# A change to a kernel

A Trainium2 kernel in Tile for eight cores. Each change is traced through the code before it is run; then its result is given, and at the end why.

## The inputs

From the reference program:

~~~python
D_MODEL = 1024
BATCH = 1
SEQ = 512
DEPTH = 1
PLE_DIM = 256
D_FF = 2816
GM_HEADS = 4
GM_HEAD_DIM = 128
GM_WIDTH = GM_HEADS * GM_HEAD_DIM
GM_CHUNK = 128
DN_HEADS = 4
DN_HEAD_DIM = 128
DN_WIDTH = DN_HEADS * DN_HEAD_DIM
DN_CHUNK = 64
N_DIR = 2
CONV_WIDTH = 5
MIX_WIDTH = GM_WIDTH + DN_WIDTH
EPS = 1e-6
SPLITS = (GM_WIDTH, 2 * GM_WIDTH, 2 * GM_WIDTH + 3 * DN_WIDTH, 2 * GM_WIDTH + 4 * DN_WIDTH,
          2 * GM_WIDTH + 4 * DN_WIDTH + N_DIR * DN_HEADS)
IN_COLS = 2 * GM_WIDTH + 4 * DN_WIDTH + 2 * N_DIR * DN_HEADS
kernel_name = 'hybrid_gmlp_gdn_macaron_encoder'
_drawn_inputs = setup_float32
def setup_float32(seed: int = 0) -> dict:
    key = jax.random.key(0)
    ks = jax.random.split(key, 32)
    f32 = jnp.float32
    L = DEPTH
    def nrm(i, shape, scale):
        return jax.random.normal(ks[i], shape, f32) * scale
    def gain(i, shape):
        return 1.0 + nrm(i, shape, 0.05)
    x = nrm(0, (BATCH, SEQ, D_MODEL), 1.0)
    p = nrm(1, (DEPTH, BATCH, SEQ, PLE_DIM), 1.0)
    a_log = jnp.log(jax.random.uniform(ks[13], (L, N_DIR, DN_HEADS), f32, 1.0, 16.0))
    dt = jnp.exp(jax.random.uniform(ks[14], (L, N_DIR, DN_HEADS), f32, math.log(1e-3), math.log(1e-1)))
    dt_bias = dt + jnp.log(-jnp.expm1(-dt))
    return {
        'x': x,
        'p': p,
        'ffn1_norm': gain(2, (L, D_MODEL)),
        'ffn1_w_gate': nrm(3, (L, D_MODEL, D_FF), D_MODEL ** -0.5),
        'ffn1_w_up': nrm(4, (L, D_MODEL, D_FF), D_MODEL ** -0.5),
        'ffn1_w_down': nrm(5, (L, D_FF, D_MODEL), D_FF ** -0.5),
        'mix_norm': gain(6, (L, D_MODEL)),
        'w_in': nrm(7, (L, D_MODEL, IN_COLS), D_MODEL ** -0.5),
        'gm_ln_g': gain(8, (L, GM_HEADS, GM_HEAD_DIM)),
        'gm_ln_b': nrm(9, (L, GM_HEADS, GM_HEAD_DIM), 0.02),
        'gm_ws': nrm(10, (L, GM_HEADS, GM_CHUNK, GM_CHUNK), GM_CHUNK ** -0.5),
        'gm_bs': 1.0 + nrm(11, (L, GM_HEADS, GM_CHUNK), 0.1),
        'dn_conv_w': nrm(12, (L, CONV_WIDTH, 3 * DN_WIDTH), CONV_WIDTH ** -0.5),
        'dn_a_log': a_log,
        'dn_dt_bias': dt_bias,
        'dn_out_norm': gain(15, (L, DN_HEAD_DIM)),
        'w_out': nrm(16, (L, MIX_WIDTH, D_MODEL), MIX_WIDTH ** -0.5),
        'ffn2_norm': gain(17, (L, D_MODEL)),
        'ffn2_w_gate': nrm(18, (L, D_MODEL, D_FF), D_MODEL ** -0.5),
        'ffn2_w_up': nrm(19, (L, D_MODEL, D_FF), D_MODEL ** -0.5),
        'ffn2_w_down': nrm(20, (L, D_FF, D_MODEL), D_FF ** -0.5),
        'ple_proj': nrm(21, (L, PLE_DIM, D_MODEL), PLE_DIM ** -0.5),
        'ple_norm': gain(22, (L, D_MODEL)),
        'ple_gate_norm': gain(23, (L, D_MODEL)),
        'ple_gate_w': nrm(24, (L, D_MODEL, D_MODEL), D_MODEL ** -0.5),
        'ple_gate_b': nrm(25, (L, D_MODEL), 0.02),
        'final_norm': gain(26, (D_MODEL,)),
    }
def setup_float32(seed=0):
    import zlib
    import numpy as np
    out = dict(_drawn_inputs(seed))
    spreads = {}
    factors = {'gm_ln_g': 3.47,
     'gm_ln_b': 8.0,
     'dn_out_norm': 3.674,
     'ffn2_norm': 3.811,
     'ple_norm': 10.168,
     'ple_gate_norm': 25.493,
     'ple_gate_b': 60.864}
    for name, (base, spread) in spreads.items():
        noise = np.random.default_rng([zlib.crc32(name.encode()), seed]).standard_normal(out[name].shape)
        drawn = base * np.exp(spread * noise) if base else spread * noise
        out[name] = __import__('jax').numpy.asarray(drawn.astype(out[name].dtype))
    for name, factor in factors.items():
        out[name] = (out[name] * factor).astype(out[name].dtype)
    return out
def setup_inputs():
    return {k: jnp.asarray(v).astype(jnp.bfloat16) for k, v in setup_float32(0).items()}
~~~

## The kernel

This version passes the check below. Parts that the changes do not touch are left out, as marked.

~~~python
import ml_dtypes
import numpy as np
import concourse.bass as bass
from concourse import mybir
AF = mybir.ActivationFunctionType
OP = mybir.AluOpType
BF = mybir.dt.bfloat16
F32 = mybir.dt.float32
I32 = mybir.dt.int32
GROUPS = [list(range(8))]
EPS = 1e-6
RB_MAGIC = 1597463007.0
def input_shard_spec():
    head = ("core_a", "core_b")
# ... lines 15 to 34 left out
        before = (i[:, None] <= i[None, :]) if d == 0 else (i[:, None] >= i[None, :])
        strict = before & (i[:, None] != i[None, :])
        slots = [np.where(before, 0.0, -1e30), np.where(strict, 0.0, -1e30)]
        for hf in range(2):
            slots.append(before[hf * 64 + p64, :].astype(np.float64))
        for hf in range(2):
# ... lines 41 to 53 left out
        bts.append(np.concatenate(slots, axis=1))
# ... lines 55 to 62 left out
def kernel(tc, ins, outs):
    nc = tc.nc
    pid = nc.partition_id()
    head = pid // 2
# ... lines 67 to 72 left out
    tabc = nc.inline_tensor(cf_np, name="tabc")
    def after(dep, on):
        tc.add_manual_dep(
            dep.ins, on.ins.name,
            mybir.DependencyInfo(mybir.DependencyClass.Sync, mybir.DependencyReason.DATA),
            reason="order",
        )
    with tc.sbuf_pool(name="sb", bufs=1) as pool, tc.psum_pool(name="ps", bufs=8) as pp:
        cur = [pool]
        def T(name, shape, dt=BF, tag=None, bufs=None, pl=None):
            kw = {}
            if tag:
                kw = dict(tag=tag, bufs=bufs or 1)
            return (pl or cur[-1]).tile(shape, dt, name=name, **kw)
        def open_pool(name):
            cm = tc.tile_pool(name=name, bufs=1, reuse_waits="tile")
            cur.append(cm.__enter__())
            return cm
        def close_pool(cm):
            cur.pop()
            cm.__exit__(None, None, None)
        def PS(name, dt=F32):
            return pp.tile([128, 512 if dt == F32 else 1024], dt, name=name, tag="bank")
        V, S, G, PE, SY = nc.vector, nc.scalar, nc.gpsimd, nc.tensor, nc.sync
        every0 = [T(f"every0_{i}", [128, 8, 4, 64]) for i in range(2)]
        every1 = [T(f"every1_{i}", [128, 8, 4, 64]) for i in range(2)]
        every2 = every0
        gall = T("gall", [128, 8, 1, 16])
        PIECES = ((0, 4), (4, 2), (6, 2))
        rs1 = [T(f"rs1_{i}", [128, 8, n, 64]) for i, (_, n) in enumerate(PIECES)]
        rs2 = rs1
        yrecv = T("yrecv", [128, 8, 2, 64])
        shared = [*[t[:] for t in every0], *[t[:] for t in every1], gall[:], yrecv[:], *[t[:] for t in rs1]]
        with tc.collective(replica_groups=GROUPS, shared_outs=shared, sems=16) as cc, \
# ... lines 107 to 116 left out
            xown = T("xown", [64, 1024])
            SY.dma_start(out=xown[:], in_=ins["x"][0])
            identt = T("identt", [128, 128])
# ... lines 120 to 127 stand in the diff
            def load_ffn(g_, u_, d_, which):
                r = []
                if g_ is not None:
                    r.append(SY.dma_start(out=g_[:], in_=ins[f"ffn{which}_w_gate"][0].rearrange("(k p) c -> p k c", p=128)))
                r.append(SY.dma_start(out=u_[:], in_=ins[f"ffn{which}_w_up"][0].rearrange("(k p) c -> p k c", p=128)))
                wd = ins[f"ffn{which}_w_down"][0]
                r.append(SY.dma_start(out=d_[:, 0:2, :], in_=wd[0:256, :].rearrange("(k p) c -> p k c", p=128)))
                r.append(SY.dma_start(out=d_[0:96, 2, :], in_=wd[256:352, :]))
                return r
            ones = T("ones", [128, 128])
            V.memset(ones[:], 1.0)
# ... lines 139 to 141 left out
            V.memset(epst[:], EPS)
            nhalf = T("nhalf", [128, 4], F32)
            V.memset(nhalf[:], -0.5)
            halfid = T("halfid", [128, 128])
            V.tensor_scalar(halfid[:], ident, 0.5, None, OP.mult)
            LNEXP, EXPTANH, SILU, GELU = "natural_log_exp_and_others", "exp_and_others", "silu_and_others", "gelu_apprx_tanh_and_others"
            table = S.preload_act_table_set
            def newton(v, n, name, iters=2):
                y0 = T(name + "_y0", [128, n], I32)
                V.tensor_scalar(y0[:], v.bitcast(I32), -0.5, RB_MAGIC, OP.mult, OP.add)
# ... lines 152 to 155 left out
                for it in range(iters):
                    t = T(f"{name}_t{it}", [128, n], F32)
                    yn = T(f"{name}_y{it + 1}", [128, n], F32)
                    if n == 1:
                        V.tensor_scalar(t[:], y, y, hv[:], OP.mult, OP.mult)
                        V.tensor_scalar(yn[:], t[:], 1.5, y, OP.add, OP.mult)
# ... lines 162 to 167 left out
            def rsqrt_act(src, n, scale, name):
                l = T(name + "_l", [128, n], F32)
                S.activation(l[:], src, AF.Ln, bias=epst[:], scale=scale)
                y = T(name + "_y", [128, n], F32)
                S.activation(y[:], l[:], AF.Exp, scale=-0.5)
                return y[:]
            def norm_T(parts, gcol, tag, out, before=None, wait=None, dest=None):
# ... lines 175 to 177 left out
                def sums(d0, n):
                    for k in range(d0, d0 + n):
                        PE.matmul(pn[:, 0:64], ones[:], sq[:, k, :], start=k == 0, stop=k == 7)
                for i, (hp, d0, n) in enumerate(parts):
# ... lines 182 to 187 left out
                    S.activation(sq[:, d0:d0 + n, :].rearrange("p k t -> p (k t)"), hp, AF.Square)
# ... lines 189 to 194 left out
                G.tensor_tensor(out[:, 6:8, :], hg[:, 6:8, :], y.unsqueeze(1).to_broadcast([128, 2, 64]), OP.mult)
# ... lines 196 to 199 left out
                if dest:
                    gather(dest[1][:], out[:, 4:8, :])
                return r
# ... lines 203 to 209 stand in the diff
                    cs = slice(d0 * 64, (d0 + n) * 64)
                    S.activation(hi[:, cs], hp, AF.Copy)
# ... lines 212 to 224 stand in the diff
            for dm in load_ffn(None, w1u, w1d, 1):
                after(dm, n0op)
            cols_r = T("cols_r", [40, 128])
            SY.dma_start(out=cols_r[0:8, :], in_=ins["mix_norm"][0].rearrange("(k p) -> k p", p=128))
            SY.dma_start(out=cols_r[8:16, :], in_=ins["ffn2_norm"][0].rearrange("(k p) -> k p", p=128))
            SY.dma_start(out=cols_r[16:24, :], in_=ins["ple_gate_norm"][0].rearrange("(k p) -> k p", p=128))
            SY.dma_start(out=cols_r[24:25, :], in_=ins["dn_out_norm"][0:1, :])
            for i in range(3):
                SY.dma_start(out=cols_r[25 + 5 * i:30 + 5 * i, :], in_=ins["dn_conv_w"][0, :, bass.ds(head * 128 + 512 * i, 128)])
            sc = T("sc", [128, 16])
            SY.dma_start(out=sc[:, 0:8], in_=ins["dn_a_log"][:, :, :].rearrange("o a b -> o (a b)").partition_broadcast(128).rearrange("p o d -> p (o d)"))
            SY.dma_start(out=sc[:, 8:16], in_=ins["dn_dt_bias"][:, :, :].rearrange("o a b -> o (a b)").partition_broadcast(128).rearrange("p o d -> p (o d)"))
            wi = ins["w_in"][0].rearrange("(k p) c -> p k c", p=128)
            wab16 = T("wab16", [128, 8, 16])
            SY.dma_start(out=wab16[:], in_=wi[:, :, 3072:3088])
            wz = T("wz", [128, 5, 8, 128])
            for j, off in enumerate((1536, 1024, 2048)):
                SY.dma_start(out=wz[:, j, :, :], in_=wi[:, :, bass.ds(head * 128 + off, 128)])
            tb = T("tb", [128, NB])
# ... lines 244 to 267 stand in the diff
            scf = T("scf", [128, 16], F32)
            ea = T("ea", [128, 8], F32)
# ... lines 270 to 272 left out
            idq = T("idq", [128, 4, 128])
            idc = T("idc", [128, 4, 64])
            def setup1():
                pc = PS("pc", BF)
                PE.transpose(pc[:, 0:40], cols_r[:], ident[0:40, 0:40])
                V.tensor_copy(colv[:], pc[:, 0:40])
                G.tensor_copy(idq[:], ident.unsqueeze(1).to_broadcast([128, 4, 128]))
                for hf in range(2):
                    hs = slice(hf * 64, (hf + 1) * 64)
                    G.tensor_copy(idc[hs, :, :], ident[hs, hs].unsqueeze(1).to_broadcast([64, 4, 64]))
                for j in range(15):
                    V.tensor_scalar(diag[:, j, :], ident, colv[:, 25 + j:26 + j], None, OP.mult)
                V.tensor_copy(scf[:], sc[:])
                for j in range(3):
                    G.memset(zp[j][:, 0:2], 0.0)
                    G.memset(zp[j][:, 514:516], 0.0)
                G.memset(ysend[:, :, 1, :], 0.0)
# ... lines 290 to 315 stand in the diff
                    if dk not in pds:
# ... lines 317 to 335 stand in the diff
                for r in range(8):
                    PE.matmul(pr[:, o:o + n * 64], halfid[:], recv[piece][:, r, :, :].rearrange("p a b -> p (a b)"),
                              start=False, stop=r == 7, skip_group_check=True)
            def reduce_norm(recv, prs, gcol, tag, out, wrhs, nw2, dest):
                parts = [(prs[0][:, 0:256], 0, 4), (prs[1][:, 0:256], 4, 4)]
                norm_T(parts, gcol, tag, out, lambda i: reduce_piece(recv, prs, i),
# ... lines 342 to 348 stand in the diff
            wout, plew, gw = T("wout", [128, 8, 1024]), T("plew", [128, 2, 1024]), T("gw", [128, 8, 1024])
# ... lines 350 to 355 stand in the diff
                          start=dk % 4 == 0, stop=False, skip_group_check=True)
            S.activation(ea[:], scf[:, 0:8], AF.Exp)
            n1 = T("n1", [128, 8, 64])
            h1p = reduce_norm(rs1, pr1, mixg, "m", n1, None, 0, every1)
            pw = PS("pw", BF)
            PE.transpose(pw[:, 0:128], ws_r[:], ident)
            pab = PS("pab")
            for hf in range(2):
                for k in range(8):
                    PE.matmul(pab[hf * 64:(hf + 1) * 64, 0:16], n1[:, k, :], wab16[:, k, :], start=k == 0, stop=k == 7)
            ab = T("ab", [128, 16], F32)
            V.tensor_tensor(ab[:, 0:8], pab[:, 0:8], scf[:, 8:16], OP.add)
# ... lines 368 to 375 left out
            V.scalar_tensor_tensor(sp[:], ab[:], 0.0, lab[:], OP.max, OP.add)
# ... lines 377 to 381 left out
            V.tensor_tensor(ghl[64:128, 0, :], gv16[64:128, :], ghl[64:128, 0, :], OP.subtract)
            gather(gall[:], ghl[:])
# ... lines 384 to 399 stand in the diff
                if j not in pz:
                    pz[j] = [PS(f"pz{j}a"), PS(f"pz{j}b")]
                for k in ks:
                    for hf in range(2):
                        PE.matmul(pz[j][hf][:, 0:256], wz[:, j, k, :], every1[k // 4][:, 4 * hf:4 * hf + 4, k % 4, :], start=k == 0, stop=k == 7)
            def zevac(j):
                r = V.tensor_copy(zp[j][:, 2:258], pz[j][0][:, 0:256])
                S.activation(zp[j][:, 258:514], pz[j][1][:, 0:256], AF.Copy)
                return r
            rows, pcv = [None] * 3, [None] * 3
            def conv(j, cs):
# ... lines 411 to 417 left out
            def silu2(j):
                rows[j] = T(f"rows{j}", [128, 4, 128])
                tw = T("tw", [128, 512], F32, tag="tw", bufs=2)
                S.activation(tw[:], pcv[j][:], AF.Tanh, scale=0.5)
                V.scalar_tensor_tensor(rows[j][:].rearrange("p c d -> p (c d)"), tw[:], 1.0, pcv[j][:], OP.add, OP.mult)
            def l2(r, nm):
                ss = l2_acts(r, nm)
                return l2_rest(r, nm, ss)
            def l2_acts(r, nm):
                jk = T("l2j" + nm, [128, 128], F32)
                ss = T("l2r" + nm, [128, 4], F32)
                for c in (2, 3):
                    S.activation(jk[:], r[:, c, :], AF.Square, accum_out=ss[:, c:c + 1])
                return ss
            def l2_rest(r, nm, ss):
                sq = T("l2s" + nm, [128, 2, 128], F32)
                V.tensor_tensor(sq[:], r[:, 0:2, :], r[:, 0:2, :], OP.mult)
                V.tensor_reduce(ss[:, 0:2], sq[:], mybir.AxisListType.X, OP.add)
                v = T("l2v" + nm, [128, 4], F32)
                V.tensor_scalar(ss[:], ss[:], 4 * EPS, None, OP.add)
                G.tensor_tensor(v[:], ss[:], nhalf[:], OP.pow)
                return v[:]
            def b4(col4):
                return col4.unsqueeze(2).to_broadcast([128, 4, 128])
            def scale4(out, in_, col4):
                for c in range(4):
                    V.tensor_scalar(out[:, c, :], in_[:, c, :], col4[:, c:c + 1], None, OP.mult)
# ... lines 445 to 458 left out
            for hf in range(2):
                gh = gs[:, 0, :].rearrange("p (c h) -> p h c", h=2)[:, hf, :]
                bh = gs[:, 1, :].rearrange("p (c h) -> p h c", h=2)[:, hf, :]
                for slot, (lhs, rhs) in enumerate(((Mh[hf], gh), (ones[:], gh), (Eh[hf], bh))):
                    PE.matmul(pgc[:, slot * 4:slot * 4 + 4], lhs, rhs, start=hf == 0 and slot == 0, stop=hf == 1, skip_group_check=True)
# ... lines 464 to 469 left out
            V.tensor_tensor(E5[:, 3, :], E5[:, 0, :], E5[:, 2, :], OP.add)
# ... lines 471 to 475 left out
            def decay(withb, slot, nm):
                pe = PS(nm)
                mask = tb[:, slot * 128:(slot + 1) * 128].unsqueeze(1).to_broadcast([128, 4, 128])
                PE.matmul(pe[:].rearrange("p (c m) -> p c m", c=4), ident, mask, start=True, stop=False, skip_group_check=True)
                for c in range(4):
                    o = pe[:, c * 128:(c + 1) * 128]
                    for hf in range(2):
                        PE.matmul(o, gb[:, 2 * c + hf, :], Mh[hf], start=False, stop=hf == 1 and not withb, skip_group_check=True)
                    if withb:
                        for hf in range(2):
                            PE.matmul(o, gb[:, 8 + 2 * c + hf, :], Eh[hf], start=False, stop=hf == 1, skip_group_check=True)
# ... lines 487 to 490 left out
            conv(0, range(4))
            pe2 = decay(True, 1, "e2")
            silu2(0)
            krow = rows[0]
            rk = l2(krow, "k")
# ... lines 496 to 501 stand in the diff
            nkb, kdc = T("nkb", [128, 4], F32), T("kdc", [128, 4], F32)
            V.scalar_tensor_tensor(nkb[:], rk, -1.0, beG, OP.mult, OP.mult)
            V.tensor_tensor(kdc[:], rk, ekd, OP.mult)
            DTc = T("DTc", [128, 4, 64])
            for hf in range(2):
                G.tensor_copy(DTc[hf * 64:(hf + 1) * 64, :, :], DTb[hf * 64:(hf + 1) * 64, :, hf * 64:(hf + 1) * 64])
            kd, R = T("kd", [128, 4, 128]), T("R", [128, 4, 256])
            G.tensor_tensor(kd[:], krow[:], b4(kdc[:]), OP.mult)
            G.tensor_tensor(R[:, :, 128:256], krow[:], b4(nkb[:]), OP.mult)
            DT7 = T("DT7", [128, 4, 128])
            G.tensor_tensor(DT7[:], DTb[:], tb[:, 768:896].unsqueeze(1).to_broadcast([128, 4, 128]), OP.mult)
# ... lines 513 to 516 left out
            S.activation(knT[:], pk[:], AF.Copy)
            pdb = PS("pdb", BF)
            for c in range(4):
                for hf in range(2):
                    ps_, pe_ = hf * 64, hf * 64 + 64
                    PE.transpose(pdb[ps_:pe_, 512 + c * 64:512 + (c + 1) * 64], DTc[ps_:pe_, c, :], ident[ps_:pe_, ps_:pe_])
            def lev(l):
                return tb[:, 896 + l * 64:896 + (l + 1) * 64].unsqueeze(1).to_broadcast([128, 4, 64])
            D1, D2, D0 = T("D1", [128, 4, 64]), T("D2", [128, 4, 64]), T("D0", [128, 4, 64])
            V.scalar_tensor_tensor(D2[:], DTc[:], -1.0, lev(1), OP.mult, OP.mult)
            V.scalar_tensor_tensor(D1[:], DTc[:], -1.0, lev(0), OP.mult, OP.mult)
# ... lines 528 to 533 stand in the diff
                for k in range(8):
                    PE.matmul(pv[:, c * 128:(c + 1) * 128], n2h[:, k, 2 * c:2 * c + 2, :].rearrange("p s t -> p (s t)"), wz[:, 3, k, :], start=k == 0, stop=k == 7)
            f_pv(0)
# ... lines 537 to 546 left out
            V.tensor_tensor(XY1[:, 0], XY1[:, 0], idc[:], OP.add)
            V.tensor_tensor(NTl[2][:], pkc3, D2[:], OP.mult)
            V.tensor_tensor(XY1[:, 1], pkc3, D1[:], OP.mult)
            V.tensor_tensor(XY1[:, 1], XY1[:, 1], idc[:], OP.add)
            V.scalar_tensor_tensor(NT[:], pkc3, -1.0, DTc[:], OP.mult, OP.mult)
            f_pv(1)
            conv(2, range(4))
            for l in range(3, 7):
                G.tensor_tensor(NTl[l][:], NT[:], lev(l - 1), OP.mult)
# ... lines 556 to 561 left out
            rqs, rqe = T("rqs", [128, 4], F32), T("rqe", [128, 4], F32)
# ... lines 563 to 576 left out
            def f_gl():
# ... lines 578 to 580 left out
                V.scalar_tensor_tensor(gl12[:, 0:1], gl[:, 1:2], fcol, gl12[:, 2:3], OP.mult, OP.add)
                V.scalar_tensor_tensor(gl12[:, 1:2], gl[:, 2:3], fcol, gl12[:, 3:4], OP.mult, OP.add)
# ... lines 583 to 589 left out
            def f_d7():
                for c in range(4):
                    PE.transpose(pdb[:, c * 128:(c + 1) * 128], DT7[:, c, :], ident)
                S.activation(D7[:].rearrange("p c m -> p (c m)"), pdb[:, 0:512], AF.Copy)
            def f_n7():
                V.scalar_tensor_tensor(N7[:], bank("pkk")[:].rearrange("p (c m) -> p c m", c=4), -1.0, D7[:], OP.mult, OP.mult)
            def f_stats():
# ... lines 597 to 600 left out
                V.tensor_scalar(lr[:], mv[:, :, 1], EPS, None, OP.add)
                G.tensor_tensor(lr[:], lr[:], nhalf[:, 0:2], OP.pow)
            def f_ln():
                for c in range(2):
                    V.tensor_scalar(vt[:, c, :], gv[:, c * 128:(c + 1) * 128], mv[:, c, 0:1], lr[:, c:c + 1], OP.subtract, OP.mult)
                G.tensor_tensor(vt[:], vt[:], lng[:].unsqueeze(1).to_broadcast([128, 2, 128]), OP.mult)
                G.tensor_tensor(vln[:], vt[:], lnb_[:].unsqueeze(1).to_broadcast([128, 2, 128]), OP.add)
            def f_puu(ks):
                for k in ks:
                    PE.matmul(bank("puu")[:, 0:256], wz[:, 4, k, :], n2h[:, k, :, :], start=k == 0, stop=k == 7)
            def f_kd():
                V.tensor_scalar(kdf[:], kd[:], fcol, None, OP.mult)
# ... lines 613 to 621 stand in the diff
                V.tensor_tensor(rqe[:], rqs[:], eG, OP.mult)
            def zevac_s(j):
                for hf in range(2):
                    S.activation(zp[j][:, 2 + 256 * hf:258 + 256 * hf], pz[j][hf][:, 0:256], AF.Copy)
            def f_pq():
                for c in range(4):
                    PE.matmul(bank("pq")[:, c * 128:(c + 1) * 128], rows[1][:, c, :], dQ[:, c, :], start=True, stop=True)
                S.activation(qnT[:], bank("pq")[:], AF.Copy)
# ... lines 630 to 634 left out
            def z1(*ks):
                return lambda: zproj(1, ks)
            def call(f, *a):
# ... lines 638 to 651 stand in the diff
            for l in range(2, 7):
                P = [None, None]
                p2s = [None, None]
                for s_ in range(2):
                    p1 = PS(f"inv_p{l}{s_}")
                    for i, c in enumerate(CH[s_]):
# ... lines 658 to 666 stand in the diff
                    p2 = p2s[s_]
# ... lines 668 to 683 stand in the diff
                pZ = PS(f"pZ{s_}")
                PE.matmul(pZ[:, 0:256], ident, idq[:, 0:2, :].rearrange("p c m -> p (c m)"), start=True, stop=False, skip_group_check=True)
                for i, c in enumerate(CH[s_]):
                    for hs in hvs:
                        os_ = slice(64 - hs.start, 128 - hs.start)
                        PE.matmul(pZ[os_, i * 128 + hs.start:i * 128 + hs.stop], N7[hs, c, os_], XY[s_][hs, 1, i, :], start=False, stop=True, skip_group_check=True)
                for i, c in enumerate(CH[s_]):
                    for hs in hvs:
                        PE.matmul(pt[hs, i * 256:(i + 1) * 256], XY[s_][hs, 1, i, :], R[hs, c, :], start=True, stop=True)
                tR, ZT = tRs[s_], ZTs[s_] = T(f"tR{s_}", [128, 2, 256]), T(f"ZT{s_}", [128, 2, 128])
                if s_ == 0:
                    V.tensor_copy(ZT[:].rearrange("p c m -> p (c m)"), pZ[:, 0:256])
                    S.activation(tR[:].rearrange("p c d -> p (c d)"), pt[:], AF.Copy)
# ... lines 697 to 703 stand in the diff
                for i in range(2):
                    PE.matmul(pu[:, i * 256:(i + 1) * 256], ZTs[s_][:, i, :], tRs[s_][:, i, :], start=True, stop=True)
                if s_ == 0:
# ... lines 707 to 714 stand in the diff
            def nwc(c):
                return un[where[c][0]][:, where[c][1], 1, :]
            pst = PS("pst")
            PE.matmul(pst[:, 0:128], kdf[:, 0, :], uc(0), start=True, stop=False)
            PE.matmul(pst[:, 0:128], kdb[:, 3, :], uc(3), start=False, stop=True)
            s1 = T("s1", [128, 128])
            S.activation(s1[:], pst[:, 0:128], AF.Copy)
            pA = PS("pA")
            AT = T("AT", [128, 2, 128])
            for i, (cf_, cb_) in enumerate(((1, 2), (2, 1))):
                o = pA[:, i * 128:(i + 1) * 128]
                PE.matmul(o, nwc(cf_), kdf[:, cf_, :], start=True, stop=False)
                PE.matmul(o, nwc(cb_), kdb[:, cb_, :], start=False, stop=True)
            for i in range(2):
                V.scalar_tensor_tensor(AT[:, i, :], identf, gl12[:, i:i + 1], pA[:, i * 128:(i + 1) * 128], OP.mult, OP.add)
            S.activation(gu[:], bank("puu")[:, 0:256], AF.Gelu_apprx_tanh)
            f_pqk()
            def step(nm, i, s_in, cf_, cb_):
                ps_ = PS(nm)
                o = ps_[:, 0:128]
                PE.matmul(o, kdf[:, cf_, :], uc(cf_), start=True, stop=False)
                PE.matmul(o, kdb[:, cb_, :], uc(cb_), start=False, stop=False)
                PE.matmul(o, AT[:, i, :], s_in[:], start=False, stop=True)
# ... lines 738 to 750 stand in the diff
                PE.matmul(psv[:, cs], vln[:, c, :], wsT[:], start=True, stop=False)
                PE.matmul(psv[:, cs], onerow[:], bs_r[:], start=False, stop=True)
            V.tensor_scalar(QF[:].rearrange("p c m -> p (c m)"), pQ[:, 128:512], fcol, None, OP.mult)
            s3 = step("st3", 1, s2, 2, 1)
            V.tensor_scalar(QB[:].rearrange("p c m -> p (c m)"), pQ[:, 0:384], bcol, None, OP.mult)
            poi, poo = PS("poi"), PS("poo")
            for c in (1, 2):
                cs = slice((c - 1) * 128, c * 128)
                PE.matmul(poi[:, cs], uc(c), QKT[:, c, :], start=True, stop=False)
                PE.matmul(poi[:, cs], (s1 if c == 1 else s2)[:], QF[:, c - 1, :], start=False, stop=False)
                PE.matmul(poi[:, cs], (s2 if c == 1 else s1)[:], QB[:, c, :], start=False, stop=True)
            for i, c in enumerate((0, 3)):
# ... lines 763 to 765 left out
            V.tensor_tensor(ysend[:, bass.ds(dirn * 4, 4), 1, :], gu[:].rearrange("p (s t) -> p s t", s=4),
                            psv[:, 0:256].rearrange("p (s t) -> p s t", s=4), OP.mult)
            V.tensor_copy(ysend[:, 2:6, 0, :], poi[:, 0:256].rearrange("p (s t) -> p s t", s=4))
            S.activation(ysend[:].rearrange("p (c e) j t -> p c e j t", e=2)[:, 0:4:3, :, 0, :],
                         poo[:, 0:256].rearrange("p (c e t) -> p c e t", c=2, e=2), AF.Copy)
            table(LNEXP)
# ... lines 772 to 777 stand in the diff
            late.append(SY.dma_start(out=plew[:], in_=ins["ple_proj"][0].rearrange("(k p) c -> p k c", p=128)))
            late.append(SY.dma_start(out=gw[:], in_=ins["ple_gate_w"][0].rearrange("(k p) c -> p k c", p=128)))
            for tl, nm in ((plen, ins["ple_norm"][0:1, :]), (fin, ins["final_norm"].rearrange("(o d) -> o d", o=1))):
                for hf in range(2):
                    late.append(SY.dma_start(out=tl[hf * 64:(hf + 1) * 64, :],
                                 in_=nm[:, hf * 512:(hf + 1) * 512].partition_broadcast(64).rearrange("p o d -> p (o d)")))
            late.append(SY.dma_start(out=gb_r[:], in_=ins["ple_gate_b"][:, :]))
            pp_ = PS("ppT", BF)
            for k in range(2):
                PE.transpose(pp_[:, k * 64:(k + 1) * 64], pown[:, k * 128:(k + 1) * 128], ident[0:64, 0:64])
            pT = T("pT", [128, 2, 64])
            V.tensor_copy(pT[:].rearrange("p k t -> p (k t)"), pp_[:, 0:128])
            ph = [PS("pha"), PS("phb")]
            for i in range(2):
                PE.matmul(ph[i][:, 0:256], ident, h1hi[:, i * 256:(i + 1) * 256], start=True, stop=False, skip_group_check=True)
                PE.matmul(ph[i][:, 0:256], ident, h1lo[:, i * 256:(i + 1) * 256], start=False, stop=False, skip_group_check=True)
# ... lines 794 to 797 left out
            warm(h1hi[:], 3, "y")
            yr = yrecv[:].rearrange("p (h e) j t -> p h e j t", e=2)
            osum = T("osum", [128, 4, 64], F32)
            V.tensor_tensor(osum[:], yr[:, :, 0, 0, :], yr[:, :, 1, 0, :], OP.add)
            ygm = T("ygm", [128, 4, 64])
            V.tensor_tensor(ygm[:], yr[:, :, 0, 1, :], yr[:, :, 1, 1, :], OP.add)
            osq = T("osq", [128, 4, 64])
            S.activation(osq[:], osum[:], AF.Square)
            oog = T("oog", [128, 256], F32)
            V.tensor_tensor(oog[:], osum[:].rearrange("p h t -> p (h t)"), og[:], OP.mult)
            pos = PS("pos")
            PE.matmul(pos[:, 0:256], ones[:], osq[:].rearrange("p h t -> p (h t)"), start=True, stop=True)
# ... lines 810 to 812 left out
            def wo(part, i):
                for dk in range(4 * i, 4 * i + 4):
                    for kt in range(4 * part, 4 * part + 4):
                        rhs = ygm[:, kt, :] if kt < 4 else ydn[:, kt - 4, :]
                        PE.matmul(ph[i][:, dk % 4 * 64:(dk % 4 + 1) * 64], wout[:, kt, dk * 128:(dk + 1) * 128], rhs,
                                  start=False, stop=kt == 7, skip_group_check=True)
            wo(0, 0)
            wo(0, 1)
            n2 = T("n2", [128, 8, 64])
            php = [(ph[0][:, 0:256], 0, 4), (ph[1][:, 0:256], 4, 4)]
# ... lines 823 to 829 stand in the diff
            PE.matmul(pes[:, 0:1], cf[:, 128:256], es[:], start=True, stop=True)
            ev, er = T("er_v", [128, 1], F32), T("er_y", [128, 1], F32)
            V.tensor_scalar(ev[:], pes[:, 0:1], 1.0 / 1024, EPS, OP.mult, OP.add)
            G.tensor_tensor(er[:], ev[:], nhalf[:, 0:1], OP.pow)
# ... lines 834 to 840 stand in the diff
                PE.matmul(pr2[i][:, 0:256], ident, h2lo[:, i * 256:(i + 1) * 256], start=False, stop=False, skip_group_check=True)
            n3 = T("n3", [128, 8, 64])
            h3p = reduce_norm(rs2, pr2, pleg, "p", n3, h2hi[:], 4, None)
            table(EXPTANH)
# ... lines 845 to 852 left out
            def resid(i):
                for q in (2 * i, 2 * i + 1):
                    for j, part in enumerate((h3hi, h3lo)):
                        for hf in range(2):
                            dk = hf * 4 + q
                            PE.matmul(ph3[i][hf * 64:(hf + 1) * 64, q % 2 * 128:(q % 2 + 1) * 128], part[:, dk * 64:(dk + 1) * 64], ident, start=j == 0, stop=j == 1)
# ... lines 859 to 865 left out
            for i in range(2):
                S.activation(th[:, i, :], pgt[i][:, 0:256], AF.Tanh, scale=0.5)
                V.scalar_tensor_tensor(h4[:, i, :], th[:, i, :], 1.0, eh[:, i * 256:(i + 1) * 256], OP.add, OP.mult)
                V.tensor_tensor(h4[:, i, :], h4[:, i, :], ph3[i][:, 0:256], OP.add)
            for i in range(2):
                S.activation(fj[:, i, :], h4[:, i, :], AF.Square, accum_out=fs[:, i:i + 1])
                PE.matmul(pfr[:, 0:1], cf[:, 128:256], fs[:, i:i + 1], start=i == 0, stop=i == 1)
# ... lines 873 to 889 left out
~~~

## The check

Each version is built for the chip and then run in the instruction-level simulator with its race detector on. The run must end, and the outputs must be finite and agree with the reference within bounds. A version can fail by a data race, a semaphore race, a deadlock, NaN or inf, wrong values, a read of memory that it has not written, or a refusal by the build. The simulator fills memory that was never written with NaN and refuses most reads of bytes that still belong to an earlier tile. Tile gives a tile its slot at its first write; tiles of one tag take their slots in the order in which the code first writes them, while other ready work may be reordered; a deadlock over slots is found when the kernel is built.

## Change 1, to the kernel above

~~~diff
--- before.py
+++ after.py
@@ -120,8 +120,9 @@
             S.dma_start(out=identt[:], in_=tabi[:, :])
             ident = identt[:]
             c0_r = T("c0_r", [8, 128])
-            S.dma_start(out=c0_r[:], in_=ins["ffn1_norm"][0].rearrange("(k p) -> k p", p=128))
+            SY.dma_start(out=c0_r[:], in_=ins["ffn1_norm"][0].rearrange("(k p) -> k p", p=128))
             p1 = open_pool("p1")
+            p1pool = cur[-1]
             w1g, w1u, w1d = T("w1g", [128, 8, 352]), T("w1u", [128, 8, 352]), T("w1d", [128, 3, 1024])
             cur.append(pool)
             SY.dma_start(out=w1g[:], in_=ins["ffn1_w_gate"][0].rearrange("(k p) c -> p k c", p=128))
@@ -203,7 +204,7 @@
             def warm(rhs, n, tag):
                 pwm = PS("warm" + tag)
                 for i in range(n):
-                    PE.matmul(pwm[:], ones[:], rhs, start=True, stop=True)
+                    PE.matmul(pwm[:, 0:rhs.shape[-1]], ones[:], rhs, start=True, stop=True)
             def hilo(parts, tag):
                 hi, lo = T("hi" + tag, [128, 512]), T("lo" + tag, [128, 512])
                 for hp, d0, n in parts:
@@ -212,13 +213,14 @@
                     V.tensor_tensor(lo[:, cs], hp, hi[:, cs], OP.subtract)
                 return hi, lo
             table(LNEXP)
+            warm(ones[:], 20, "i")
+            px = [PS("pxa"), PS("pxb")]
+            for dk in range(8):
+                PE.matmul(px[dk // 4][:, dk % 4 * 64:(dk % 4 + 1) * 64], xown[:, dk * 128:(dk + 1) * 128], ident[0:64, 0:64], start=True, stop=True)
             pc0 = PS("pc0", BF)
             PE.transpose(pc0[:, 0:8], c0_r[:], ident[0:8, 0:8])
             col0 = T("col0", [128, 8], F32)
             V.tensor_copy(col0[:], pc0[:, 0:8])
-            px = [PS("pxa"), PS("pxb")]
-            for dk in range(8):
-                PE.matmul(px[dk // 4][:, dk % 4 * 64:(dk % 4 + 1) * 64], xown[:, dk * 128:(dk + 1) * 128], ident[0:64, 0:64], start=True, stop=True)
             n0 = T("n0", [128, 8, 64])
             n0op = norm_T([(px[0][:, 0:256], 0, 4), (px[1][:, 0:256], 4, 4)], col0[:], "x", n0, dest=every0)
             table(SILU)
@@ -244,24 +246,16 @@
             SY.dma_start(out=tb[:], in_=tabb[bass.ds(dirn, 1)].rearrange("o p f -> (o p) f"))
             tf = T("tf", [128, 2], F32)
             SY.dma_start(out=tf[:], in_=tabf[bass.ds(dirn, 1)].rearrange("o p f -> (o p) f"))
-            for j, off in ((3, 512), (4, 0)):
-                SY.dma_start(out=wz[:, j, :, :], in_=wi[:, :, bass.ds(head * 128 + off, 128)])
             wzg = T("wzg", [128, 8, 512])
             SY.dma_start(out=wzg[:], in_=wi[:, :, 2560:3072])
             cf = T("cf", [128, 256], F32)
-            SY.dma_start(out=cf[:], in_=tabc[:, :])
             ws_r = T("ws_r", [128, 128])
-            SY.dma_start(out=ws_r[:], in_=ins["gm_ws"][0, 0])
             bs_r = T("bs_r", [1, 128])
-            SY.dma_start(out=bs_r[:], in_=ins["gm_bs"][0])
             lng, lnb_ = T("lng", [128, 128]), T("lnb", [128, 128])
-            SY.dma_start(out=lng[:], in_=ins["gm_ln_g"][0].partition_broadcast(128).rearrange("p o d -> p (o d)"))
-            SY.dma_start(out=lnb_[:], in_=ins["gm_ln_b"][0].partition_broadcast(128).rearrange("p o d -> p (o d)"))
             pown = T("pown", [64, 256])
-            SY.dma_start(out=pown[:], in_=ins["p"][0, 0])
             identf = cf[:, 0:128]
             fcol, bcol = tf[:, 0:1], tf[:, 1:2]
-            warm(n0[:].rearrange("p k t -> p (k t)"), 5, "0")
+            warm(n0[:].rearrange("p k t -> p (k t)"), 7, "0")
             colv = T("colv", [128, 40], F32)
             mixg, ffn2g, pleg, outn = colv[:, 0:8], colv[:, 8:16], colv[:, 16:24], colv[:, 24:25]
             diag = T("diag", [128, 15, 128])
@@ -290,26 +284,41 @@
                 V.tensor_scalar(hout[:], outn, 0.5, None, OP.mult)
             hout = T("hout", [128, 1], F32)
             FFW = ((0, 128), (128, 128), (256, 96))
-            def ffn(mov, wg, wu, wd, dests, tag, mid=None):
+            def merge_tail(wg, wu, eng, tag, pl):
+                wm = T("wm" + tag, [128, 8, 192], pl=pl)
+                for o, w_, a, n in ((0, wg, 256, 64), (128, wg, 320, 32), (64, wu, 256, 64), (160, wu, 320, 32)):
+                    eng.tensor_copy(wm[:, :, o:o + n], w_[:, :, a:a + n])
+                return wm
+            def ffn(mov, wg, wu, wd, wm, dests, tag, mid=None):
                 hT = T("hT" + tag, [128, 3, 512])
-                sgs = []
-                pgs = [PS(f"pg{tag}{f}") for f in range(3)]
+                SG = lambda i: T(f"sg{tag}{i}", [128, 512], F32, tag="sg", bufs=3, pl=pool)
+                pgs = [PS(f"pg{tag}{f}") for f in range(2)]
                 for kh in range(2):
-                    for f, (o, m) in enumerate(FFW):
+                    for f in range(2):
                         for k in range(4 * kh, 4 * kh + 4):
-                            PE.matmul(pgs[f][0:m, :], wg[:, k, o:o + m], mov(k), start=k == 0, stop=k == 7)
-                for f, (o, m) in enumerate(FFW):
-                    sg = T(f"sg{tag}{f}", [128, 512], F32, tag="sg", bufs=3, pl=pool)
-                    S.activation(sg[0:m, :], pgs[f][0:m, :], AF.Silu)
-                    sgs.append(sg)
-                table(LNEXP)
+                            PE.matmul(pgs[f][:], wg[:, k, f * 128:(f + 1) * 128], mov(k, 0, 8), start=k == 0, stop=k == 7)
+                sgs = [SG(0), SG(1)]
+                for f in range(2):
+                    S.activation(sgs[f][:], pgs[f][:], AF.Silu)
+                pA, pB, sA = PS("pA" + tag), PS("pB" + tag), SG(2)
                 if mid:
                     mid()
-                for f, (o, m) in enumerate(FFW):
+                for k in range(8):
+                    PE.matmul(pA[:], wm[:, k, 0:128], mov(k, 0, 8), start=k == 0, stop=k == 7)
+                S.activation(sA[64:128, :], pA[0:64, :], AF.Silu)
+                V.tensor_tensor(hT[0:64, 2, :], sA[64:128, :], pA[64:128, :], OP.mult)
+                for k in range(8):
+                    for hf in range(2):
+                        PE.matmul(pB[hf * 64:(hf + 1) * 64, 0:256], wm[:, k, 128:192], mov(k, 4 * hf, 4 * hf + 4), start=k == 0, stop=k == 7)
+                for hf in range(2):
+                    S.activation(sA[hf * 64 + 32:hf * 64 + 64, 0:256], pB[hf * 64:hf * 64 + 32, 0:256], AF.Silu)
+                    V.tensor_tensor(hT[64:96, 2, hf * 256:(hf + 1) * 256], sA[hf * 64 + 32:hf * 64 + 64, 0:256], pB[hf * 64 + 32:hf * 64 + 64, 0:256], OP.mult)
+                table(LNEXP)
+                for f in range(2):
                     pu = PS(f"pu{tag}{f}")
                     for k in range(8):
-                        PE.matmul(pu[0:m, :], wu[:, k, o:o + m], mov(k), start=k == 0, stop=k == 7)
-                    V.tensor_tensor(hT[0:m, f, :], sgs[f][0:m, :], pu[0:m, :], OP.mult)
+                        PE.matmul(pu[:], wu[:, k, f * 128:(f + 1) * 128], mov(k, 0, 8), start=k == 0, stop=k == 7)
+                    V.tensor_tensor(hT[:, f, :], sgs[f][:], pu[:], OP.mult)
                 snds = [T(f"snd{tag}{piece}", [128, 8, n, 64], tag=f"snd{piece}", pl=pool) for piece, (_, n) in enumerate(PIECES)]
                 pds = {}
                 def down(dk, fs):
@@ -317,19 +326,20 @@
                         pds[dk] = PS(f"pd{tag}{dk}")
                     for f in fs:
                         m = FFW[f][1]
-                        PE.matmul(pds[dk][:], wd[0:m, f, dk * 128:(dk + 1) * 128], hT[0:m, f, :], start=f == 0, stop=f == 2)
+                        PE.matmul(pds[dk][:], wd[0:m, f, dk * 128:(dk + 1) * 128], hT[0:m, f, :], start=f == 0, stop=f == 1)
                 for dk in range(3):
-                    down(dk, (0, 1))
+                    down(dk, (0, 2))
                 for piece, (d0, n) in enumerate(PIECES):
                     for q in range(n):
                         dk = d0 + q
-                        down(dk, (2,) if dk < 3 else (0, 1, 2))
+                        down(dk, (1,) if dk < 3 else (0, 2, 1))
                         src = pds[dk][:].rearrange("p (s t) -> p s t", s=8)
                         if q % 2:
-                            S.activation(snds[piece][:, :, q, :], src, AF.Copy)
+                            ev = S.activation(snds[piece][:, :, q, :], src, AF.Copy)
                         else:
                             V.tensor_copy(snds[piece][:, :, q, :], src)
                     alltoall(dests[piece][:], snds[piece][:])
+                return ev
             def reduce_piece(recv, prs, piece):
                 d0, n = PIECES[piece]
                 pr, o = prs[d0 // 4], (d0 % 4) * 64
@@ -342,7 +352,8 @@
                        (lambda: warm(wrhs, nw2, "s" + tag)) if nw2 else None, dest)
                 return parts
             cur.pop()
-            ffn(lambda k: every0[k // 4][:, :, k % 4, :], w1g, w1u, w1d, rs1, "a", setup1)
+            wm1 = merge_tail(w1g, w1u, V, "1", p1pool)
+            lastev = ffn(lambda k, a, b: every0[k // 4][:, a:b, k % 4, :], w1g, w1u, w1d, wm1, rs1, "a", setup1)
             close_pool(p1)
             plate = open_pool("plate")
             w2g, w2u, w2d = T("w2g", [128, 8, 352]), T("w2u", [128, 8, 352]), T("w2d", [128, 3, 1024])
@@ -350,6 +361,17 @@
             plen, fin = T("plen", [128, 512]), T("fin", [128, 512])
             gb_r = T("gb_r", [1, 1024])
             cur.append(pool)
+            mids = []
+            for j, off in ((3, 512), (4, 0)):
+                mids.append(SY.dma_start(out=wz[:, j, :, :], in_=wi[:, :, bass.ds(head * 128 + off, 128)]))
+            mids.append(SY.dma_start(out=cf[:], in_=tabc[:, :]))
+            mids.append(SY.dma_start(out=ws_r[:], in_=ins["gm_ws"][0, 0]))
+            mids.append(SY.dma_start(out=bs_r[:], in_=ins["gm_bs"][0]))
+            mids.append(SY.dma_start(out=lng[:], in_=ins["gm_ln_g"][0].partition_broadcast(128).rearrange("p o d -> p (o d)")))
+            mids.append(SY.dma_start(out=lnb_[:], in_=ins["gm_ln_b"][0].partition_broadcast(128).rearrange("p o d -> p (o d)")))
+            mids.append(SY.dma_start(out=pown[:], in_=ins["p"][0, 0]))
+            for dm in mids:
+                after(dm, lastev)
             pr1 = [PS("pr1a"), PS("pr1b")]
             for dk in range(8):
                 PE.matmul(pr1[dk // 4][:, dk % 4 * 64:(dk % 4 + 1) * 64], xown[:, dk * 128:(dk + 1) * 128], ident[0:64, 0:64],
@@ -384,16 +406,8 @@
             table(EXPTANH)
             h1hi, h1lo = hilo(h1p, "1")
             V.tensor_copy(wsT[:], pw[:, 0:128])
-            pzg = PS("pzg")
-            for hh in range(4):
-                for k in range(8):
-                    PE.matmul(pzg[:, hh * 64:(hh + 1) * 64], wzg[:, k, hh * 128:(hh + 1) * 128], n1[:, k, :], start=k == 0, stop=k == 7)
-            warm(n1[:].rearrange("p k t -> p (k t)"), 1, "1")
-            zg = T("zg", [128, 256], F32)
-            S.activation(zg[:], pzg[:, 0:256], AF.Tanh, scale=0.5)
+            warm(n1[:].rearrange("p k t -> p (k t)"), 3, "1")
             og = T("og", [128, 256], F32)
-            V.scalar_tensor_tensor(og[:], zg[:], 1.0, pzg[:, 0:256], OP.add, OP.mult)
-            G.tensor_scalar(og[:], og[:], hout[:], None, OP.mult)
             pm = open_pool("pm")
             pz = {}
             def zproj(j, ks):
@@ -496,6 +510,10 @@
             dexp(DTb, pe2)
             pe1 = decay(False, 0, "e1")
             zproj(2, range(2, 8))
+            pzg = PS("pzg")
+            for hh in range(4):
+                for k in range(8):
+                    PE.matmul(pzg[:, hh * 64:(hh + 1) * 64], wzg[:, k, hh * 128:(hh + 1) * 128], n1[:, k, :], start=k == 0, stop=k == 7)
             V.tensor_copy(n2h[:, 4:8].rearrange("p k s t -> p s k t"), every1[1][:, bass.ds(dirn * 4, 4), :, :])
             dK, dQ, dE = T("dK", [128, 4, 128]), T("dQ", [128, 4, 128]), T("dE", [128, 4, 128])
             scale4(dK, idq, rk)
@@ -528,6 +546,10 @@
             zevac(2)
             V.scalar_tensor_tensor(D0[:], pdb[:, 512:768].rearrange("p (c m) -> p c m", c=4), -1.0, lev(6), OP.mult, OP.mult)
             dexp(DT, pe1)
+            zg = T("zg", [128, 256], F32)
+            S.activation(zg[:], pzg[:, 0:256], AF.Tanh, scale=0.5)
+            V.scalar_tensor_tensor(og[:], zg[:], 1.0, pzg[:, 0:256], OP.add, OP.mult)
+            G.tensor_scalar(og[:], og[:], hout[:], None, OP.mult)
             table(GELU)
             pv = PS("pv")
             def f_pv(c):
@@ -613,9 +635,15 @@
                 V.tensor_scalar(kdb[:], kd[:], bcol, None, OP.mult)
             qs = {}
             def f_qa():
-                qs["ss"] = l2_acts(rows[1], "q")
+                jk = T("l2jq", [128, 128], F32)
+                ss = qs["ss"] = T("l2rq", [128, 4], F32)
+                for c in range(4):
+                    S.activation(jk[:], rows[1][:, c, :], AF.Square, accum_out=ss[:, c:c + 1])
             def f_qb():
-                qs["rq"] = l2_rest(rows[1], "q", qs["ss"])
+                ss, v = qs["ss"], T("l2vq", [128, 4], F32)
+                V.tensor_scalar(ss[:], ss[:], 4 * EPS, None, OP.add)
+                G.tensor_tensor(v[:], ss[:], nhalf[:], OP.pow)
+                qs["rq"] = v[:]
             def f_qn():
                 V.tensor_scalar(rqs[:], qs["rq"], 128.0 ** -0.5, None, OP.mult)
                 scale4(dQ, idq, rqs[:])
@@ -638,14 +666,14 @@
                 return lambda: f(*a)
             fa = {2: (z1(0, 1), f_kd, f_gl),
                   3: (z1(4, 5), call(f_rows, 2), f_rv),
-                  4: (call(conv, 1, (0, 1)), f_n7, f_stats),
+                  4: (call(conv, 1, (0, 1)), f_n7),
                   5: (call(f_puu, range(4)), call(f_rows, 1)),
-                  6: (f_qb, f_ln)}
+                  6: (f_stats,)}
             fb = {2: (z1(2, 3), f_gv, call(f_tw, 2)),
                   3: (z1(6, 7), call(zevac_s, 1), f_pkk, f_d7),
                   4: (call(conv, 1, (2, 3)), call(f_tw, 1)),
                   5: (call(f_puu, range(4, 8)), f_qa),
-                  6: ()}
+                  6: (f_qb,)}
             CH = ((0, 3), (1, 2))
             hvs = [slice(hf * 64, (hf + 1) * 64) for hf in range(2)]
             XY = [XY1[:, :, 0:4:3, :], XY1[:, :, 1:3, :]]
@@ -658,9 +686,8 @@
                         for hs in hvs:
                             PE.matmul(p1[hs, i * 64:(i + 1) * 64], NTl[l][hs, c, :], XY[s_][hs, 0, i, :], start=True, stop=True)
                     p2 = p2s[s_] = PS(f"inv_q{l}{s_}")
-                    PE.matmul(p2[:, 0:256].rearrange("p (j c m) -> p j c m", j=2, c=2), ident, XY[s_], start=True, stop=False, skip_group_check=True)
                     P[s_] = T(f"P{l}{s_}", [128, 2, 64], tag=f"P{s_}", bufs=2)
-                    V.tensor_copy(P[s_][:].rearrange("p c m -> p (c m)"), p1[:, 0:128])
+                    S.activation(P[s_][:].rearrange("p c m -> p (c m)"), p1[:, 0:128], AF.Copy)
                 for fn in fa[l]:
                     fn()
                 for s_ in range(2):
@@ -668,16 +695,18 @@
                     for i in range(2):
                         for hs in hvs:
                             if l < 6:
-                                PE.matmul(p2[hs, i * 64:(i + 1) * 64], XY[s_][hs, 1, i, :], P[s_][hs, i, :], start=False, stop=True, skip_group_check=True)
-                            PE.matmul(p2[hs, 128 + i * 64:128 + (i + 1) * 64], P[s_][hs, i, :], XY[s_][hs, 1, i, :], start=False, stop=True, skip_group_check=True)
+                                PE.matmul(p2[hs, i * 64:(i + 1) * 64], XY[s_][hs, 1, i, :], P[s_][hs, i, :], start=True, stop=True)
+                            PE.matmul(p2[hs, 128 + i * 64:128 + (i + 1) * 64], P[s_][hs, i, :], XY[s_][hs, 1, i, :], start=True, stop=True)
                     XYn = T(f"XY{l}{s_}", [128, 2, 2, 64], tag=f"XY{s_}", bufs=2)
+                    p24 = p2[:, 0:256].rearrange("p (j c m) -> p j c m", j=2, c=2)
                     if l < 6:
-                        S.activation(XYn[:].rearrange("p j c m -> p (j c m)"), p2[:, 0:256], AF.Copy)
+                        V.tensor_tensor(XYn[:], p24, XY[s_], OP.add)
                     else:
-                        S.activation(XYn[:, 1].rearrange("p c m -> p (c m)"), p2[:, 128:256], AF.Copy)
+                        V.tensor_tensor(XYn[:, 1], p24[:, 1], XY[s_][:, 1], OP.add)
                     XY[s_] = XYn[:]
                 for fn in fb[l]:
                     fn()
+            f_qn()
             tRs, ZTs = [None, None], [None, None]
             for s_ in range(2):
                 pt = PS(f"pt{s_}")
@@ -697,7 +726,7 @@
                 else:
                     S.activation(ZT[:].rearrange("p c m -> p (c m)"), pZ[:, 0:256], AF.Copy)
                     V.tensor_copy(tR[:].rearrange("p c d -> p (c d)"), pt[:])
-            f_qn()
+            f_ln()
             un = [T(f"un{s_}", [128, 2, 2, 128]) for s_ in range(2)]
             for s_ in range(2):
                 pu = PS(f"sol{s_}")
@@ -707,8 +736,9 @@
                     S.activation(un[s_][:].rearrange("p c j d -> p (c j d)"), pu[:], AF.Copy)
                 else:
                     V.tensor_copy(un[s_][:].rearrange("p c j d -> p (c j d)"), pu[:])
-            scale4(dE, idq, rqe[:])
             f_pq()
+            for c in range(4):
+                S.activation(dE[:, c, :], idq[:, c, :], AF.Copy, scale=rqe[:, c:c + 1])
             where = {0: (0, 0), 3: (0, 1), 1: (1, 0), 2: (1, 1)}
             def uc(c):
                 return un[where[c][0]][:, where[c][1], 0, :]
@@ -738,13 +768,13 @@
                 so = T(nm + "s", [128, 128])
                 S.activation(so[:], o, AF.Copy)
                 return so
+            s2 = step("st2", 0, s1, 1, 2)
             pQ = PS("pQ")
             QF, QB = T("QF", [128, 3, 128]), T("QB", [128, 3, 128])
             for c in (1, 2, 0, 3):
                 cs = slice(c * 128, (c + 1) * 128)
                 PE.matmul(pQ[:, cs], rows[1][:, c, :], dE[:, c, :], start=True, stop=False)
                 PE.matmul(pQ[:, cs], nwc(c), QKT[:, c, :], start=False, stop=True)
-            s2 = step("st2", 0, s1, 1, 2)
             psv = PS("psv")
             for c in range(2):
                 cs = slice(c * 128, (c + 1) * 128)
@@ -772,6 +802,7 @@
             alltoall(yrecv[:], ysend[:])
             close_pool(pm)
             pf = open_pool("pf")
+            wm2 = merge_tail(w2g, w2u, G, "2", None)
             late = []
             late.append(SY.dma_start(out=wout[:], in_=ins["w_out"][0].rearrange("(k p) c -> p k c", p=128)))
             late += load_ffn(w2g, w2u, w2d, 2)
@@ -823,7 +854,7 @@
             norm_T(php, ffn2g, "f", n2, lambda i: wo(1, i) if i < 2 else None, dest=every2)
             table(SILU)
             h2hi, h2lo = hilo(php, "2")
-            warm(n2[:].rearrange("p k t -> p (k t)"), 4, "2")
+            warm(n2[:].rearrange("p k t -> p (k t)"), 7, "2")
             ej, es = T("er_j", [128, 512], F32), T("er_s", [128, 1], F32)
             S.activation(ej[:], pe_[:], AF.Square, accum_out=es[:])
             pes = PS("pes")
@@ -834,7 +865,7 @@
             eh = T("eh", [128, 512], F32)
             V.tensor_scalar(eh[:], pe_[:], er[:], 0.5, OP.mult, OP.mult)
             G.tensor_tensor(eh[:], eh[:], plen[:], OP.mult)
-            ffn(lambda k: every2[k // 4][:, :, k % 4, :], w2g, w2u, w2d, rs2, "b")
+            ffn(lambda k, a, b: every2[k // 4][:, a:b, k % 4, :], w2g, w2u, w2d, wm2, rs2, "b")
             pr2 = [PS("pr2a"), PS("pr2b")]
             for i in range(2):
                 PE.matmul(pr2[i][:, 0:256], ident, h2hi[:, i * 256:(i + 1) * 256], start=True, stop=False, skip_group_check=True)
~~~

### Trace

1. The diff, hunk by hunk.
   - `c0_r` load moves from the S queue to SY; `p1pool = cur[-1]` names the p1 pool.
   - `warm` writes only `rhs.shape[-1]` columns.
   - `warm(ones[:], 20, "i")` is added, and `pxa`/`pxb` come before `pc0`.
   - Eight loads (`wz` 3 and 4, `cf`, `ws_r`, `bs_r`, `lng`, `lnb_`, `pown`) move past the first `ffn`, tied to `lastev`; warm "0" goes 5 to 7.
   - `merge_tail` builds `wm` [128,8,192]; `ffn` uses banks `pA`, `pB` and tag `sg`; the `down` order becomes 0, 2, 1.
   - `wm1` uses V and p1; `pzg`/`zg`/`og` move later, into pm's lifetime.
   - `f_qa`, `f_qb`, `f_stats`, `f_ln`, `f_qn`, `dE` and step "st2" move or change engine.
   - The inverse loop drops the identity matmul and adds `XY` on V; `P` is copied on S.
   - `wm2 = merge_tail(w2g, w2u, G, "2", None)` is added after `open_pool("pf")`; the second `ffn` takes it; warm "2" goes 4 to 7.

2. Start hunks. With `ones[:]`, `rhs.shape[-1]` is 128, so matmul output and moving operand are both 128 wide. With `n0` flattened it is 512, one full bank. `c0_r` is still written before `PE.transpose(pc0[:, 0:8], c0_r[:], ...)`. `px` reads `xown` and `ident`, both loaded above. Nothing is read early here.

3. Moved loads. Who reads these tiles before the new place? `identf = cf[:, 0:128]` is only a view. `wz[:, 3]` is first read in `f_pv`, `ws_r` in `PE.transpose(pw[:, 0:128], ws_r[:], ident)` after `reduce_norm`, and `pown` at `ppT`. All come later in the code than the `mids` list. `lastev` is `ev`, set at odd `q`: the last trip has piece 2, `q` = 1, `dk` = 7, so `ev` is bound. The edge runs from an evacuation that needs none of those eight loads, so no cycle is visible.

4. `merge_tail` indices. Copies run (o, a, n): gate 256..319 to 0..63, up 256..319 to 64..127, gate 320..351 to 128..159, up 320..351 to 160..191. Total 64+64+32+32 = 192, matching the shape.

5. First `ffn`, tail tile. `pA` rows 0..63 hold gate and 64..127 up. `S.activation(sA[64:128, :], pA[0:64, :], AF.Silu)` then `hT[0:64, 2, :]` = `sA[64:128]` × `pA[64:128]`: one PSUM input, both starting at partition 64. For `pB`, hf = 0 writes rows 0..63 for sources 0..3 and hf = 1 writes rows 64..127 for sources 4..7. Silu goes to `sA` rows 32..63 and 96..127, multiplied by `pB` rows 32..63 and 96..127 into `hT[64:96, 2, 0:256]` and `[.., 256:512]`. Rows 96..127 of `sA` are overwritten after the first product reads them; Tile's write-after-read tracking holds that back. Rows 0..95 of `hT[:, 2]` are thus complete, and `down` reads `hT[0:96, 2, :]`.

6. Accumulation in `down`. For dk 0..2: f = 0 starts, f = 2 adds, then f = 1 stops. For dk 3..7: 0, 2, 1. `m` = `FFW[f][1]` is 128, 96, 128. The start is first in every bank. In `pB` each k alternates halves, with separate quadrants 0-1 and 2-3, so one half's start clears nothing of the other's; the Trainium skill, page "PSUM — Partial Sum Buffer", gives the cleared region as the bank times the quadrants written.

7. `wm1`. V reads `w1g` and `w1u`. `w1g` is loaded right after `p1` opens; `w1u` by `load_ffn(None, w1u, w1d, 1)` after `n0op`. Both writes stand in the code before `wm1 = merge_tail(w1g, w1u, V, "1", p1pool)`. `close_pool(p1)` follows `ffn`. So the first use has its data.

8. `wm2`. Does the same hold? The new order is:
   `pf = open_pool("pf")`
   `wm2 = merge_tail(w2g, w2u, G, "2", None)`
   `late = []` ... `late += load_ffn(w2g, w2u, w2d, 2)`.
   `w2g` and `w2u` are created by `T("w2g", [128, 8, 352])` in `plate`, without a write. Their printed writes are the two DMAs inside `load_ffn` with `which` = 2, three lines after the read. `merge_tail` is not deferred: `eng.tensor_copy(wm[:, :, o:o + n], w_[:, :, a:a + n])` is traced on the spot. The first trip reads `w2g[:, :, 256:320]` on GpSimd with no earlier writer.

9. Could Tile move the DMA ahead? Tile takes dependencies from the access order traced. A read followed by a write gives a write-after-read edge, so the load waits for the copy, not the copy for the load. Could a left-out line have loaded `w2g` earlier? `load_ffn` for set 2 is printed as part of `late`, and a second load of it would be pointless; the printed lines show none. Nothing closes this.

10. What the read meets: `w2g` has no first write, hence no contents of its own. The bytes are either never written (NaN filled) or those of tiles that held the space, such as p1's, since `plate` opened after `close_pool(p1)`. Were the read tolerated, `wm2` would carry that into `pA`/`pB` of the second `ffn` and NaN or garbage into `h2`; the bad read comes first.

11. Remaining places. Inverse loop: p2 blocks are single start/stop matmuls on disjoint columns; a start clears bits, not data, so `V.tensor_tensor(XYn[:], p24, XY[s_], OP.add)` sees all of them, with one PSUM input. At l = 6 only columns 128..255 are written and only `p24[:, 1]` is read. `f_qa` (fb[5]) follows `f_rows(1)` (fa[5]); `f_qb` (fb[6]) precedes `f_qn`, which sets `rqe` before `dE`. `f_stats` (fa[6]) precedes `f_ln`. `vln` is read later, in the `psv` matmuls.

12. `pzg` now holds a bank from `zproj(2, ...)` to the `og` product. The lines holding other allocations there are partly left out, so an exact count of 8 banks cannot be formed. Its readers, `zg` and `og`, need only `pzg`, `hout` and LUT work, and come before `pv`; no cycle shows.

13. Weighing: the `wm2` read before `load_ffn(w2g, w2u, w2d, 2)` is certain on every schedule. It should be met as a read of unwritten memory; a refusal at build time is a lesser possibility, since the tile has no slot at the read. Everything else traced holds. The forecast is a failure by a read of never-written or foreign bytes.

Verdict before the run: it reads memory that it has not written, or goes out of bounds (chance of passing: 4 in 100).

### Result

The version read memory that it had not written, or went out of bounds.

~~~text
concourse.bass_interp.WorkerFailure: Worker process crashed during simulation: 1 (exit code 1), 2 (exit code 1), 3 (exit code 1), 4 (exit code 1), 5 (exit code 1), 6 (exit code 1), 7 (exit code 1), 8 (exit code 1)
Worker 1 raised RuntimeError: Attempt to read data for sbuf tensor w2g_425 (id: 65) accessed memory that's potentially conflicting with
- w1g_130 (line 86, id: 18)
(The other workers' errors are in this exception's `raised`, and on stderr.)
~~~

## Trying a fix

Steps 8 to 10 found it: `w2g_425` is the tile `wm2 = merge_tail(...)` reads before its load, and `w1g_130` the p1 tile whose bytes lie there. A repair must trace set 2's loads before these copies. `wm1` and the `mids` loads show no such slip.

~~~diff
--- before.py
+++ after.py
@@ -803,8 +803,8 @@
             close_pool(pm)
             pf = open_pool("pf")
-            wm2 = merge_tail(w2g, w2u, G, "2", None)
             late = []
             late.append(SY.dma_start(out=wout[:], in_=ins["w_out"][0].rearrange("(k p) c -> p k c", p=128)))
             late += load_ffn(w2g, w2u, w2d, 2)
+            wm2 = merge_tail(w2g, w2u, G, "2", None)
             late.append(SY.dma_start(out=plew[:], in_=ins["ple_proj"][0].rearrange("(k p) c -> p k c", p=128)))
             late.append(SY.dma_start(out=gw[:], in_=ins["ple_gate_w"][0].rearrange("(k p) c -> p k c", p=128)))
~~~

The four GpSimd copies now follow the writes of `w2g` and `w2u`, so Tile makes them wait for both loads, and `wm2` stays in `pf` at the same size. The new risk is a Pool queue held by those loads, or a cycle if a left-out line ties `late` to later Pool work; neither looks likely. Code after the crash, such as the second `ffn`, is unproven by the run but traced sound. Chance of passing: 85 in 100.

The patched version passed the check.

The run confirms that the second `ffn` agrees with the reference once `wm2` is built after set 2's loads; on a chip it was not run. The patch cures the fault and adds no order beyond those loads. It gives up only the place of the four copies directly after `open_pool("pf")`, where they had no data to copy. No other printed place needs mending. The left-out lines were allowed for as a risk in the forecast, and the patch rests on none.

## Why change 1 failed

The deciding rule is the check's: most reads of bytes that still belong to an earlier tile are refused, the read by this GpSimd `tensor_copy` among them. Before the change, no printed line read `w2g` or `w2u` between their creation and `load_ffn(w2g, w2u, w2d, 2)`; the second `ffn`, traced later, was ordered behind the DMAs.

A chip would be harmed too, by the code's order: the merged tail of the second `ffn` would be built from whatever the space held, likely weights of the first `ffn`, with no error (not run).

The trace in hindsight. The forecast was right. Step 8 decided it by the order of the two calls, and step 9 showed why Tile cannot turn that order round. Step 10 left two cases open, NaN fill or old tiles' bytes; the message settles it as old bytes, which step 10 had named through p1. Step 13's "lesser possibility" of a build refusal is settled: the run reached the simulator.

Step 10 errs in one detail: `h2hi` and `h2lo` are formed by `hilo(php, "2")` before the second `ffn` runs, so bad values from `wm2` would go through `hTb` into `rs2` and the `pr2` sums behind `h3p`, not into `h2`. Step 11 is inexact in calling the `p2` blocks disjoint in columns: the two `hs` halves use the same columns on different partitions, so different quadrants, and its conclusion stands. Neither slip bears on the forecast.

Step 12 rested on left-out lines for the bank count, and step 9 partly on no hidden load. The patched version, which keeps the rest of the change, bears out step 12 as far as the check goes, and the message bears out step 9.

To carry over. When a change adds a helper that copies from a tile, find that tile's first write in code order and see that it precedes the call; Tile orders a later load after the read and never supplies the missing data.
